# A change to a kernel

A Trainium2 kernel in Tile. Each change is traced through the code before it is run; then its result is given, and at the end why.

## The inputs

From the reference program:

~~~python
D_MODEL = 1024
BATCH = 1
SEQ = 512
DEPTH = 1
PLE_DIM = 256
RMS_EPS = 1e-6
ROPE_THETA = 10000.0
RET_HEADS = 8
RET_DK = D_MODEL // RET_HEADS
RET_DV = 2 * RET_DK
RET_CHUNK = 128
RET_QK_W = RET_HEADS * RET_DK
RET_V_W = RET_HEADS * RET_DV
NSA_HEADS = 16
NSA_GROUPS = 2
NSA_HPG = NSA_HEADS // NSA_GROUPS
NSA_DH = 64
NSA_Q_W = NSA_HEADS * NSA_DH
NSA_KV_W = NSA_GROUPS * NSA_DH
NSA_GATE_W = 3 * NSA_HEADS
CMP_LEN = 32
CMP_STRIDE = 16
CMP_HIDDEN = 256
SEL_BLOCK = 64
SEL_TOPN = 8
WINDOW = 512
NSA_QBLOCK = 64
FORCE_SCORE = 1e6
NEG_INF = -1e30
MLP_HIDDEN = 4 * D_MODEL
IN_SPLITS = [RET_QK_W, RET_QK_W, RET_V_W, RET_V_W, NSA_Q_W] + [NSA_KV_W] * 6 + [NSA_GATE_W]
D_IN = sum(IN_SPLITS)
kernel_name = "hybrid_retention_nsa_gated_block"
_drawn_inputs = setup_inputs
def setup_inputs(seed: int = 0) -> dict:
    key = jax.random.key(seed)
    ks = jax.random.split(key, 24)
    nrm = lambda k, shape, fan_in: jax.random.normal(k, shape, jnp.float32) * (fan_in ** -0.5)
    gain = lambda k, shape: 1.0 + 0.02 * jax.random.normal(k, shape, jnp.float32)
    L = DEPTH
    offs = jax.random.randint(ks[2], (BATCH, 1), 0, 1024, dtype=jnp.int32)
    return {
        "x": jax.random.normal(ks[0], (BATCH, SEQ, D_MODEL), jnp.float32),
        "p": jax.random.normal(ks[1], (DEPTH, BATCH, SEQ, PLE_DIM), jnp.float32),
        "positions": offs + jnp.arange(SEQ, dtype=jnp.int32)[None, :],
        "norm_mix_g": gain(ks[3], (L, D_MODEL)),
        "w_in": nrm(ks[4], (L, D_MODEL, D_IN), D_MODEL),
        "ret_gn_g": gain(ks[5], (L, RET_V_W)),
        "w_ret_o": nrm(ks[6], (L, RET_V_W, D_MODEL), RET_V_W),
        "cmp_pe_k": 0.1 * jax.random.normal(ks[7], (L, CMP_LEN, NSA_DH), jnp.float32),
        "cmp_k_w1": nrm(ks[8], (L, CMP_LEN * NSA_DH, CMP_HIDDEN), CMP_LEN * NSA_DH),
        "cmp_k_w2": nrm(ks[9], (L, CMP_HIDDEN, NSA_DH), CMP_HIDDEN),
        "cmp_pe_v": 0.1 * jax.random.normal(ks[10], (L, CMP_LEN, NSA_DH), jnp.float32),
        "cmp_v_w1": nrm(ks[11], (L, CMP_LEN * NSA_DH, CMP_HIDDEN), CMP_LEN * NSA_DH),
        "cmp_v_w2": nrm(ks[12], (L, CMP_HIDDEN, NSA_DH), CMP_HIDDEN),
        "w_nsa_o": nrm(ks[13], (L, NSA_Q_W, D_MODEL), NSA_Q_W),
        "w_merge_gate": nrm(ks[14], (L, D_MODEL, 2 * D_MODEL), D_MODEL),
        "w_out": nrm(ks[15], (L, D_MODEL, D_MODEL), D_MODEL),
        "norm_mlp_g": gain(ks[16], (L, D_MODEL)),
        "w_mlp_up": nrm(ks[17], (L, D_MODEL, MLP_HIDDEN), D_MODEL),
        "w_mlp_down": nrm(ks[18], (L, MLP_HIDDEN, D_MODEL), MLP_HIDDEN),
        "norm_ple_g": gain(ks[19], (L, D_MODEL)),
        "w_ple_gate": nrm(ks[20], (L, D_MODEL, D_MODEL), D_MODEL),
        "w_ple_proj": nrm(ks[21], (L, PLE_DIM, D_MODEL), PLE_DIM),
        "norm_final_g": gain(ks[22], (D_MODEL,)),
    }
def setup_inputs(seed=0):
    import zlib
    import numpy as np
    out = dict(_drawn_inputs(seed))
    spreads = {}
    factors = {'norm_mix_g': 4.362,
     'ret_gn_g': 8.0,
     'cmp_pe_k': 22.559,
     'cmp_pe_v': 30.16,
     'norm_mlp_g': 12.611,
     'norm_ple_g': 200.0,
     'norm_final_g': 22.487,
     'w_ple_gate': 21.688,
     'p': 8.0,
     'w_ple_proj': 8.0}
    for name, (base, spread) in spreads.items():
        noise = np.random.default_rng([zlib.crc32(name.encode()), seed]).standard_normal(out[name].shape)
        drawn = base * np.exp(spread * noise) if base else spread * noise
        out[name] = __import__('jax').numpy.asarray(drawn.astype(out[name].dtype))
    for name, factor in factors.items():
        out[name] = (out[name] * factor).astype(out[name].dtype)
    return out
~~~

## The kernel

This version passes the check below. Parts that the changes do not touch are left out, as marked.

~~~python
from contextlib import ExitStack
import numpy as np
import concourse.bass as bass
import concourse.tile as tile
from concourse import mybir
F32 = mybir.dt.float32
F32R = mybir.dt.float32r
I32 = mybir.dt.int32
AF = mybir.ActivationFunctionType
ALU = mybir.AluOpType
AX = mybir.AxisListType
PSUM = bass.MemoryType.PSUM
P = 128
S = 512
D = 1024
KT = D // P
NH = 8
NQ = 4
# ... lines 19 to 27 left out
C_ID, C_CADD, C_C01 = 0, 128, 256
C_INVR, C_SGNR, C_INVN, C_SGNN = 288, 289, 291, 292
C_COLS = 294
G_MIX, G_MLP, G_PLE, G_GN = 0, 8, 16, 24
class Piece:
    def __init__(self, src, n=1024, width=512, keep=None, mark=0):
# ... lines 34 to 39 stand in the diff
        i = c0 // self.width
        c = slice(c0 - i * self.width, c1 - i * self.width)
        return self.hi[i][:, c], self.lo[i][:, c]
class Item:
    def __init__(self, cost, pe=None, post=None, parts=(), look=None, apart=False, eager=False):
        self.cost, self.pe, self.post, self.parts = cost, pe, post, tuple(parts)
        self.apart = apart
        self.eager = eager
        self.look = (4 - len(self.parts) if self.parts else 0) if look is None else look
def weave(a, b):
    ta, tb = sum(i.cost for i in a) or 1, sum(i.cost for i in b) or 1
    out, ca, cb = [], 0.0, 0.0
    a, b = list(a), list(b)
    while a or b:
        if not b or (a and ca / ta <= cb / tb):
            ca += a[0].cost
            out.append(a.pop(0))
        else:
            cb += b[0].cost
            out.append(b.pop(0))
    return out
class Op:
    def __init__(self, eng, cost, fn, deps=(), prio=0.0, take=(), give=()):
        self.eng, self.cost, self.fn, self.deps, self.prio = eng, cost, fn, [d for d in deps if d], prio
        self.take, self.give = tuple(take), tuple(give)
        self.end = None
def arrange(ops, rings):
    lag = {"pe": 0.2, "act": 0.15, "dve": 0.15, "pool": 0.15, "dma": 0.0}
    free = dict.fromkeys(lag, 0.0)
    ring = {tag: [] for tag in rings}
    slot, out = {}, []
# ... lines 71 to 93 left out
        op.end = free[op.eng] = t + op.cost
# ... lines 95 to 104 left out
def _layer_kernel(ctx, tc, a, out):
    nc = tc.nc
    pe, act, dve, pool, sp = nc.tensor, nc.scalar, nc.vector, nc.gpsimd, nc.sync
    ctx.enter_context(tc.manual_schedule())
    open_pools = {}
    P_ = {}
    def open_(name, **kw):
        g = tc.tile_pool(name=name, reuse_waits="tile", **kw)
        P_[name] = g.__enter__()
        open_pools[name] = g
        return P_[name]
    def close(*names):
        for n in names:
            open_pools.pop(n).__exit__(None, None, None)
    const = open_("const", bufs=1)
    wp = open_("wp", bufs=2)
    sm = open_("sm", bufs=2)
    dram = open_("dram", bufs=1, space=bass.MemoryType.DRAM)
    psp = open_("psp", bufs=1, space=PSUM)
    def bank(tag, shape=(P, S)):
        return psp.tile(list(shape), F32, tag=tag, name="ps_" + tag, bufs={"s": 2, "t": 2}.get(tag, 1))
    psp.tile([P, 2 * S], F32, tag="s", name="ps_s", bufs=2)
    order, pieces_ = [], []
    deferred = []
    done, issued = set(), [0]
    def issue(p):
# ... lines 131 to 142 stand in the diff
        if p.keep:
            return P_[p.keep].tile([P, c.stop - c.start], F32R, name=f"{tag}_{p.keep}_{p.mark}_{i}")
        return wp.tile([P, c.stop - c.start], F32R, tag=tag, name=tag, bufs=4)
    def split_part(p, i, low=True, eng=dve):
        if not p.width and p.keep:
            return
# ... lines 149 to 151 left out
        c = slice(i * p.width, min((i + 1) * p.width, p.n))
        if i not in p.hi:
            p.hi[i] = part_tile(p, i, c, "hi")
            act.activation(p.hi[i], p.raw[:, c], AF.Copy)
        if low and i not in p.lo:
            p.lo[i] = part_tile(p, i, c, "lo")
            eng.tensor_tensor(p.lo[i], p.raw[:, c], p.hi[i].bitcast(F32), op=ALU.subtract)
            if c.stop == p.n and not p.keep:
                used(p)
    def used(p):
        done.add(p)
        while issued[0] < len(pieces_) and (issued[0] < 3 or pieces_[issued[0] - 3] in done):
            issue(pieces_[issued[0]])
    def defer(fn):
        deferred.append(fn)
    def run(items):
        for it in items:
            order.extend(it.parts)
        for p, _ in order:
            if p not in pieces_ and not p.keep:
                pieces_.append(p)
        n = 0
        for it in items:
            for _ in it.parts:
                if not it.apart:
                    split(n)
                n += 1
            if it.pe:
                it.pe()
            for p, _ in it.parts:
                if not p.width and not p.keep:
                    used(p)
            if it.post and it.eager:
                it.post()
            ahead, j = it.look, n
            while ahead and j < len(order) and (order[j][0].raw is not None or order[j][0].keep):
                ahead -= bool(order[j][0].width)
                split(j, ahead > 0)
                j += 1
            if it.pe and it.cost > 0.25:
                for fn in [deferred.pop(0) for _ in range(len(deferred))]:
                    fn()
            if it.post and not it.eager:
                it.post()
    def mm3(ps, sh, sl, mh, ml, first, last):
        pe.matmul(ps, sh, mh, start=first, stop=False)
        pe.matmul(ps, sh, ml, start=False, stop=False)
        pe.matmul(ps, sl, mh, start=False, stop=last)
    def dense(tag, pieces, xs, post, nsub=2, off=0):
        st = {}
        get, nk = xs
        mats = [(pieces[(k + off) // 8], (k + off) % 8 * P, k) for k in range(nk)]
        its, seen = [], set()
        for part in np.array_split(np.arange(nk), nsub):
            mine = [mats[i] for i in part]
            new = []
            for p, c, _ in mine:
                for q in p.parts(c, c + P):
                    if q not in seen:
                        seen.add(q)
                        new.append(q)
            def go(mine=mine):
                if "ps" not in st:
                    st["ps"] = bank(tag)
                x = get()
                for p, c, k in mine:
                    mm3(st["ps"], *p.cols(c, c + P), *x[k], k == 0, k == nk - 1)
            fin = (lambda: post(st["ps"])) if part[-1] == nk - 1 else None
            its.append(Item(0.65 * len(mine), go, fin, new))
        return its
# ... lines 222 to 242 left out
    def parts(pool_, t, tag, name, late=False, **kw):
        hi = pool_.tile(list(t.shape), F32R, tag=tag + "h", name=name + "h", **kw)
        lo = pool_.tile(list(t.shape), F32R, tag=tag + "l", name=name + "l", **kw)
        act.activation(hi, t, AF.Copy)
        low = lambda: dve.tensor_tensor(lo, t, hi.bitcast(F32), op=ALU.subtract)
        if late:
            defer(low)
        else:
            low()
        return hi, lo
    T = {"blk": {}}
    cst = const.tile([P, C_COLS], F32, name="cst")
    gains = const.tile([P, 40], F32, name="gains")
    ident = cst[:, C_ID : C_ID + P]
    ident_r = const.tile([P, P], F32R, name="ident_r")
    mask_r = const.tile([P, 256], F32R, name="mask_r")
    ones = const.tile([P, 2], F32, name="ones")
# ... lines 260 to 265 stand in the diff
            for t in range(NQ):
                for i, acc in enumerate(accs):
                    pe.matmul(ps[:, 2 * t : 2 * t + 2], T[acc][:, t * P : (t + 1) * P], ones[:, 0:2], start=i == 0, stop=i == len(accs) - 1)
            T["ss"] = ps
        def after():
            v = sm.tile([P, NQ], F32, tag=tag + "v", name="v")
            dve.tensor_scalar(v, T["ss"][:, 0 : 2 * NQ].rearrange("p (t o) -> p t o", o=2)[:, :, 0], 1.0 / D, EPS, op0=ALU.mult, op1=ALU.add)
            T[tag] = rsqrt(v, NQ, tag)
        return Item(0.3, sums, after)
    def over_partitions(tag, dst):
        def go():
            T["bc"] = bank("t")
            for t in range(NQ):
                pe.matmul(T["bc"][:, t * P : (t + 1) * P], T[tag][:, t : t + 1].broadcast_to([P, P]), ident, start=True, stop=True)
        return Item(0.9, go, lambda: act.activation(dst(), T["bc"], AF.Copy))
    items = []
    add = items.append
    def tables():
        H = S // 2
        def angles():
            ang, kk, kh = T["tb"] = [*(P_["n1"].tile([P, S], F32, name=f"tb{i}") for i in range(2)), P_["nx"].tile([P, S], F32, tag="nr1", name="tb2")]
            dve.tensor_copy(kk[:, 0:H], T["pos_i"])
            for i, ci in enumerate((C_INVN, C_INVR)):
                dve.tensor_scalar_mul(ang[:, i * H : (i + 1) * H], kk[:, 0:H], cst[:, ci : ci + 1])
            dve.tensor_scalar(kk, ang, float(1.0 / (2 * np.pi)), MAGIC, op0=ALU.mult, op1=ALU.add)
            dve.tensor_scalar_add(kk, kk, -MAGIC)
        def turns_():
# ... lines 293 to 295 left out
            dve.tensor_tensor(kk, kk, kh, op=ALU.subtract)
        folds = [(c, x) for c in (TWO_PI_1, TWO_PI_2, TWO_PI_3) for x in (2, 1)]
        def folded(last):
            ang, kk, kh = T["tb"]
            for c, x in folds[3 * last : 3 * last + 3]:
                dve.scalar_tensor_tensor(ang, T["tb"][x], -c, ang, op0=ALU.mult, op1=ALU.add)
            if last:
                dve.tensor_scalar(ang, ang, -3.1415925, 3.1415925, op0=ALU.max, op1=ALU.min)
                act.activation(kk, ang, AF.Abs)
        def ends(n, name, cs, o):
            ang, kk, _ = T["tb"]
            s_ = slice(n * H, n * H + H)
# ... lines 308 to 323 left out
    def start():
# ... lines 325 to 334 left out
        nx = open_("nx", bufs=1, side="right")
# ... lines 336 to 357 left out
        T["acc"] = ap.tile([P, S], F32, name="acc")
# ... lines 359 to 363 left out
    def square_x(k):
        sq = T["acc"] if k == 0 else P_["a0"].tile([P, S], F32, tag="sq", name="sq", bufs=2)
        act.activation(sq, T["xT"][:, k, :], AF.Square)
        if k:
            dve.tensor_tensor(T["acc"], T["acc"], sq, op=ALU.add)
    add(Item(0, start))
    for nh in range(2):
        for t in range(NQ):
            def go(nh=nh, t=t):
                w = w_pp[nh]
                T["pp"] = bank("dvss"[t])
                q = slice(t * P, (t + 1) * P)
                for k in range(2):
                    mm3(T["pp"], T["p"][k][0][:, q], T["p"][k][1][:, q], *w.cols(k * S, (k + 1) * S), k == 0, k == 1)
            def post(nh=nh, t=t):
# ... lines 379 to 385 left out
                    dve.tensor_scalar_mul(sb, T["pp"], 0.5)
# ... lines 387 to 391 left out
            if (nh, t) == (0, 3):
                bc = over_partitions("n0", lambda: T["rb"])
# ... lines 394 to 408 left out
    def rope_nsa(ps, scale=1.0, add=True):
        t1 = P_["nx"].tile([P, S], F32, tag="nr1", name="nr1")
        t2 = P_["nx"].tile([P, S], F32, tag="nr2", name="nr2")
# ... lines 412 to 416 left out
        pool.tensor_tensor(t1, t1, t2, op=ALU.add)
# ... lines 418 to 427 left out
    for k in range(KT):
        add(Item(0, None, lambda k=k: make_h(k + 2) if k + 2 <= KT else None))
        def go(k=k):
            if k == 0:
                T["nv"] = [bank(x, (P, NV)) for x in ("d", "v", "s", "s")]
            w = w_nv[k // 3].cols(k % 3 * NV, (k % 3 + 1) * NV)
            for t in range(NQ):
                q = slice(t * P, (t + 1) * P)
                mm3(T["nv"][t], T["h"][k][0][:, q], T["h"][k][1][:, q], *w, k == 0, k == KT - 1)
        add(Item(1.5, go, post_nv if k == KT - 1 else None, w_nv[k // 3].parts(k % 3 * NV, (k % 3 + 1) * NV) if k > 1 else (), 2))
    def cmp_start():
        n1 = open_("n1", bufs=1)
# ... lines 440 to 454 left out
        p.raw = T["o_ret"][:, 2 * c : 2 * c + 2, :].rearrange("p a b -> p (a b)")
# ... lines 456 to 473 left out
    def post_kc(ps):
        t1 = rope_nsa(ps)
# ... lines 476 to 482 left out
        def post(ps):
            t1 = rope_nsa(ps, 0.125)
            defer(lambda: take(t1))
# ... lines 486 to 501 left out
    def compress(i):
        w1 = w_cmp[i]
        st = {}
        its = []
        for c2 in range(2):
            def go(c2=c2):
                if c2 == 0:
                    st["pc"] = bank("st"[i])
                for c in (2 * c2, 2 * c2 + 1):
                    for j in range(4):
                        jj = 4 * c + j
                        r0 = 64 * (j % 2)
                        pe.matmul(st["pc"][r0 : r0 + 62, 0:256], T["blk"][i][:, jj, 0:62], w1[c].raw[:, j * 256 : (j + 1) * 256], start=jj < 2, stop=jj >= 14)
# ... lines 515 to 523 left out
                dve.tensor_tensor(pc[0:62], pc[0:62], st["pc"][0:62, 0:256], op=ALU.add)
                pc = pc[0:62]
                sq = st["sq"] = n1.tile([64, 256], F32, tag="gl1", name="gl1")
# ... lines 527 to 530 left out
        def gelu():
            sq = st["sq"]
# ... lines 533 to 578 left out
    def rope_ret(h, which):
        def post(ps):
            rw = P_["rw"]
            t1 = rw.tile([P, S], F32, tag="t1", name="rope1")
            t2 = rw.tile([P, S], F32, tag="t2", name="rope2")
            cos, sin = T["cos_r"], T["sin_r"]
            dve.tensor_tensor(t1, ps, cos, op=ALU.mult)
            dve.tensor_tensor(t2[0:64], ps[64:128], sin[64:128], op=ALU.mult)
            dve.tensor_tensor(t2[64:128], ps[0:64], sin[0:64], op=ALU.mult)
            dve.tensor_tensor(t1, t1, t2, op=ALU.add)
            R[h][which] = parts(rw, t1, "r" + which, "r" + which, late=True)
        return post
    def head_dense(h):
        its = []
# ... lines 593 to 595 left out
        for e in range(2):
            def post_g(ps, e=e):
                th = P_["rw"].tile([P, S], F32, tag="t3", name="th")
# ... lines 599 to 613 left out
        for k2 in range(4):
            def go(k2=k2):
                if k2 == 0:
                    R[h]["pv"] = [bank("d", (P, 2, 256)), bank("v", (P, 2, 256))]
                if k2 == 2:
                    R[h]["dec"] = P_["rw"].tile([P, S], F32, tag="dec", name="dec")
                    sp.dma_start(R[h]["dec"], a["decay"][h])
                for t in range(NQ):
                    q = slice(t * P, (t + 1) * P)
                    for k in (2 * k2, 2 * k2 + 1):
                        w = wv[k // 4].cols(k % 4 * 256, (k % 4 + 1) * 256)
                        mm3(R[h]["pv"][t // 2][:, t % 2, :], T["h"][k][0][:, q], T["h"][k][1][:, q], *w, k == 0 and t % 2 == 0, k == KT - 1 and t % 2 == 1)
# ... lines 626 to 629 left out
    def head_core(h):
        r = R[h]
        r["in"] = []
        its = []
        def inner(m2):
            def go():
                r["pi"] = [bank("t"), bank("t")]
                for i in range(2):
                    mb = 2 * m2 + i
                    c = slice(mb * P, (mb + 1) * P)
                    (qh, ql), (kh, kl) = r["q"], r["k"]
                    mm3(r["pi"][i][:, : S - mb * P], kh[:, c], kl[:, c], qh[:, mb * P :], ql[:, mb * P :], True, True)
            def post():
                for i in range(2):
                    mb = 2 * m2 + i
                    n = S - mb * P
                    t = P_["rw"].tile([P, S], F32, tag="t4", name="inn", bufs=2)
                    dve.tensor_tensor(t[:, :n], r["pi"][i][:, :n], r["dec"][:, :n], op=ALU.mult)
                    r["in"].append(parts(P_["rw"], t[:, :n], f"in{mb}", "in", late=True))
            return Item(0.8, go, post)
        its += [inner(0), inner(1)]
        def go():
            po = r["po"] = bank("s", (P, NQ, 256))
            vh, vl = r["v"]
            for nb in range(NQ):
                for mb in range(nb + 1):
                    ih, il = r["in"][mb]
                    c = slice((nb - mb) * P, (nb - mb + 1) * P)
                    mm3(po[:, nb, :], ih[:, c], il[:, c], vh[:, mb, :], vl[:, mb, :], mb == 0, mb == nb)
        def post():
# ... lines 660 to 669 left out
            on = r["on"] = P_["rw"].tile([P, NQ, 256], F32, tag="on", name="on")
# ... lines 671 to 691 left out
        its.append(Item(0.9, turn, gated, eager=h == NH - 1))
        return its
    def ret_out(pr):
        its = []
        for n2 in range(KT // 2):
            p = Piece(a["w_ret_o"][pr, n2])
            for i in range(2):
                n = 2 * n2 + i
                def post(ps, n=n):
                    o = T["o_ret"][:, n, :]
                    if pr == 0:
                        act.activation(o, ps, AF.Copy)
                    else:
                        dve.tensor_tensor(o, ps, o, op=ALU.add)
                its += dense("dv"[i], [p], (lambda: R[2 * pr]["ret"] + R[2 * pr + 1]["ret"], 4), post, 1, off=4 * i)
        return its
    def mixed(dense_items, core_items, at=(2, 4, 5, 8)):
        o, core, n = [], dict(zip(at, core_items)), 0
        for it in dense_items:
            o.append(it)
            if it.cost > 2:
                n += 1
                if n in core:
                    o.append(core.pop(n))
        return o + list(core.values())
    d0 = head_dense(0)
    sil0, g0, v0, qk0 = d0[0], d0[1:5], d0[5:9], d0[9:13]
    c1, c0 = compress(1), compress(0)
    tb = table_items
    block_items = lambda i: [Item(0, None, lambda g=g: blocks(i, (g,))) for g in range(2)]
    b1, b0 = block_items(1), block_items(0)
# ... lines 723 to 730 stand in the diff
        if h % 2 == 0:
            items += ret_out(h // 2 - 1)
    q_cat = [None] * 4
    def q_rope(quad, pr, ps):
        st = {}
        def turn():
            st["t"], st["t2"] = rope_nsa(ps(), add=False)
        def both():
            pool.tensor_tensor(st["t"], st["t"], st["t2"], op=ALU.add)
        def hi():
            if pr == 0:
                q_cat[quad] = P_["q"].tile([P, 4, S], F32R, tag="q", name="qcat")
            for o in range(2):
                r_ = slice(64 * o, 64 * o + 64)
                act.activation(q_cat[quad][r_, 2 * pr + o, :], st["t"][r_], AF.Copy)
        def lo():
            for o in range(2):
                r_ = slice(64 * o, 64 * o + 64)
                o_ = slice(64 * (1 - o), 64 * (1 - o) + 64)
                qc = q_cat[quad][:, 2 * pr + o, :]
                pool.tensor_tensor(qc[o_], st["t"][r_], qc[r_].bitcast(F32), op=ALU.subtract)
        return turn, both, hi, lo
    def q_items(i, tag):
        def post(ps):
            turn, both, hi, lo = q_rope(i // 2, i % 2, lambda: ps)
            turn()
            both()
            defer(lambda: (hi(), lo()))
# ... lines 759 to 763 left out
    def att_start():
        close("rt")
        nf = open_("nf", bufs=1, side="right")
# ... lines 767 to 772 left out
    class Unit:
        def __init__(self, quad, qt):
            self.quad, self.qt, self.g = quad, qt, quad // 2
            self.qs = slice(qt * P, (qt + 1) * P)
            self.nk = (qt + 1) * P
            self.blocks = [(kb, br) for kb in range(qt + 1) for br in range(2)]
            if qt == 3:
                self.spans, self.base = [(0, 512, 32), (512, 1024, 544)], 0
            else:
                self.spans, self.base = [(224, 512, 0)] + ([(512, 512 + 256 * qt, 288)] if qt else []), 256
            self.t, self.pt = {}, {}
# ... lines 784 to 845 left out
        def scale(self, i):
# ... lines 847 to 888 left out
        def ops(self, index, q_ready, before):
# ... lines 890 to 895 left out
            cols = sum(hi - lo for lo, hi, _ in self.spans)
            tag = f"pr{qt}"
            s, mx, ex = [], [], []
            for j in range(4):
                first = j == 0
# ... lines 901 to 909 left out
            scale = [op("pool", 1.0, lambda i=i: self.scale(i), [gated]) for i in range(nb)]
# ... lines 911 to 913 left out
            last = op("pe", 0.22, self.out_c, [lc], take=["v"], give=[("pch", hc)])
            first, t = last, tc_
            for i in range(nb):
# ... lines 917 to 919 left out
                last = op("pe", 0.43, lambda i=i: self.out(i), [lo, last], give=[("pth", hi), ("ptl", lo)])
# ... lines 921 to 923 left out
    def fill_ops(p, prio, post):
# ... lines 925 to 929 left out
        raw = op("dma", 3.5, None, take=["raw"])
# ... lines 931 to 934 left out
        last = None
        for k, it in enumerate(dense("d", [p], hs, lambda ps: st.update(ps=ps), 8)):
            i = k // 4
            last = op("pe", 0.65, it, [los[i], last], take=["d"] * (k == 0), give=[("hi", his[i]), ("lo", los[i])] * (k % 4 == 3))
            if k == 0:
                first = last
        post(op, lambda: st["ps"], last, first)
        return out
    def gate_ret(n, prio):
        o = lambda: T["o_ret"][:, n, :]
        def post(op, ps, last, first):
            th = op("act", 0.48, lambda: act.activation(ps(), ps(), AF.Tanh, scale=0.5), [last])
            op("dve", 0.66, lambda: dve.scalar_tensor_tensor(o(), ps(), 1.0, o(), op0=ALU.add, op1=ALU.mult), [th], give=[("d", first)])
        return fill_ops(Piece(a["w_merge_gate"][n]), prio, post)
    th = {}
    def gate_nsa(n, prio):
        def tanh(ps):
            th[n] = P_["th"].tile([P, S], F32, tag="th", name="th")
            act.activation(th[n], ps(), AF.Tanh, scale=0.5)
        def post(op, ps, last, first):
            op("act", 0.48, lambda: tanh(ps), [last], give=[("d", first)])
# ... lines 956 to 958 left out
    def q_fill(i, prio):
        quad, pr = i // 2, i % 2
        def post(op, ps, last, first):
            rope, both, hi, lo = q_rope(quad, pr, ps)
            r = op("dve", 2.0, rope, [last], take=["nr"], give=[("d", first)])
            x = op("pool", 1.25, both, [r])
            h = op("act", 1.04, hi, [x], take=["q"] * (pr == 0))
            if pr == 0:
                q_taken[quad] = h
            q_done[quad].append(op("pool", 2.46, lo, [h], give=[("nr", r)]))
        return fill_ops(Piece(a["w_nsa"][4 + i]), prio, post)
    units = [Unit(quad, qt) for quad in range(4) for qt in (0, 3, 2, 1)]
    fill = [gate_ret(n, at) for n, at in enumerate((6.5, 18, 7.5, 18, 11, 1.5, 15.5, 1))]
    fill += [gate_nsa(n, at) for n, at in enumerate((15, 10, -2))]
    fill += [q_fill(4 + n, at) for n, at in enumerate((-1.5, 4.5, 4.5, 8.5))]
    for quad in (0, 1):
        q_taken[quad] = Op("dma", 0.0, None, take=["q"])
    ops = [q_taken[0], q_taken[1]] + sum(fill, [])
    scored, turned = {}, None
    for i, u in enumerate(units):
# ... lines 979 to 981 left out
    for quad, s_ in scored.items():
        ops.append(Op("dma", 0.0, None, s_, give=[("q", q_taken[quad])]))
    rings = {"s": 2, "t": 2, "v": 1, "d": 1, "pth": 2, "ptl": 2, "pch": 1, "ol": 1, "raw": 3, "hi": 4, "lo": 4, "nr": 1, "q": 2}
    rings.update({f"pr{qt}": 1 for qt in range(NQ)})
    ops = arrange(ops, rings)
    for i, op in enumerate(ops):
        if isinstance(op.fn, Item):
            op.fn.apart, op.fn.look, op.fn.cost = True, 0, 0
            add(op.fn)
        elif op.fn:
            add(Item(0, op.fn))
        if i == len(ops) - 12:
            add(Item(0, look=2))
    ms = []
# ... lines 996 to 1003 stand in the diff
    def next_bank():
        turn_[0] += 1
        return BANKS[turn_[0] % len(BANKS)]
    add(Item(0, merge_start))
    def nsa_parts(quad):
        for p in range(2):
            T["nsa_p"].append(parts(P_["np"], T["nsa"][quad][:, p, :], f"n{quad}{p}", "np"))
    def gate_items(n):
        def post(ps):
            th[n] = P_["mw"].tile([P, S], F32, tag="th", name="th", bufs=3 + 2)
            act.activation(th[n], ps, AF.Tanh, scale=0.5)
        return dense(next_bank(), [Piece(a["w_merge_gate"][8 + n])], hs, post)
    def merge_items(n):
        def post_m(ps):
            t = P_["mw"].tile([P, S], F32, tag="t", name="mt")
            dve.scalar_tensor_tensor(t, th[n], 1.0, ps, op0=ALU.add, op1=ALU.mult)
            dve.tensor_tensor(t, t, T["o_ret"][:, n, :], op=ALU.add)
            hi = P_["mp"].tile([P, S], F32R, name=f"m_hi{n}")
            lo = P_["mp"].tile([P, S], F32R, name=f"m_lo{n}")
            act.activation(hi, t, AF.Copy, scale=0.5)
            dve.scalar_tensor_tensor(lo, t, 0.5, hi.bitcast(F32), op0=ALU.mult, op1=ALU.subtract)
            ms.append((hi, lo))
        return dense(next_bank(), [Piece(a["w_nsa_o"][n])], (lambda: T["nsa_p"], KT), post_m)
    for q, it in enumerate(gate_items(3) + gate_items(3 + 1)):
        items += [it, Item(0, None, lambda q=q: nsa_parts(q))]
    for n in range(KT):
        items += merge_items(n)
# ... lines 1031 to 1049 stand in the diff
        else:
            sq = P_["ew"].tile([P, S], F32, tag="sq", name="sq")
            act.activation(sq, x, AF.Square)
            dve.tensor_tensor(T[acc], T[acc], sq, op=ALU.add)
    for n in range(KT):
        def load_x(n=n):
            T["xs", n] = P_["ew"].tile([P, S], F32, tag="xs", name="xs")
# ... lines 1057 to 1114 stand in the diff
    def turn_x(t, f2):
        f = slice(f2 * S, (f2 + 1) * S)
        def go():
# ... lines 1118 to 1138 stand in the diff
            act.activation(sq[:, : c1 - c0], x(), AF.Square, accum_out=T["ss2"][:, t, col : col + 1])
            if gained_:
                pool.tensor_tensor(x(), x(), T["gf"][:, f], op=ALU.mult)
        return gate_, take, square
    def deliver(t, cols):
        st = {}
        def factors():
            ss = T["ss2"][:, t, :]
            v = sm.tile([P, 1], F32, tag="fv", name="fv")
            dve.tensor_scalar(v, ss[:, 0:1], 1.0 / D, EPS, op0=ALU.mult, op1=ALU.add)
            for c in range(1, cols):
                dve.scalar_tensor_tensor(v, ss[:, c : c + 1], 1.0 / D, v, op0=ALU.mult, op1=ALU.add)
            st["r"] = rsqrt(v, 1, "fn")
        def scaled():
# ... lines 1153 to 1166 stand in the diff
    def ple(nh, t, k, ps, c0=0, c1=S):
        kk = k % 2
        w = w_pg[nh][k // 2].cols(kk * S + c0, kk * S + c1)
        mm3(ps[:, : c1 - c0], T["gx"][k][0][:, t * P : (t + 1) * P], T["gx"][k][1][:, t * P : (t + 1) * P], *w, k == 0, k == KT - 1)
    first = []
    for k in range(KT):
        for t in range(NQ):
            def go(k=k, t=t):
                if k == t == 0:
                    for i, x in enumerate(("d", "v", "s", "s")):
                        pw[0, i] = bank(x)
                ple(0, t, k, pw[0, t])
            first.append(Item(0.65, go, None, [(w_pg[0][k // 2], k % 2)] if t == 0 else ()))
            if k > 1 and t % 2:
                first.append(Item(0.0, None, lambda i=2 * (k - 2) + t // 2: split_part(w_pg[1][i // 2], i % 2, True, pool)) if 2 * (k - 2) + t // 2 < 8 else Item(0))
    turns = [turn_x(t, f2) for f2 in range(2) for t in range(NQ)]
    items += weave(first[:16], turns[:4])
    items += [token_rstd(("acc2",), "n2"), Item(0, None, rhalf)]
    items += weave(first[16:], turns[4:])
    behind = []
    f_ = [finish(t, 0, S, lambda t=t: pw[0, t], 0) for t in range(NQ)]
    behind.append(f_[0][0])
# ... lines 1189 to 1192 left out
    for t in range(NQ):
        for c0, c1 in ([(0, S)] if t < NQ - 1 else [(0, S // 2), (S // 2, S)]):
            for k2 in range(4):
                def go(t=t, c0=c0, c1=c1, k2=k2):
                    if k2 == 0:
                        pw[1, t, c0] = bank(next(banks))
                    for k in (2 * k2, 2 * k2 + 1):
                        ple(1, t, k, pw[1, t, c0], c0, c1)
# ... lines 1201 to 1245 left out
def layout(x, p, positions, norm_mix_g, w_in, ret_gn_g, w_ret_o, cmp_pe_k, cmp_k_w1, cmp_k_w2, cmp_pe_v, cmp_v_w1, cmp_v_w2,
# ... lines 1247 to 1249 left out
    col = np.cumsum([0, 1024, 1024, 2048, 2048, 1024] + [128] * 6 + [48])
# ... lines 1251 to 1254 left out
    def cols(v):
        return v.reshape(-1, P).T
# ... lines 1257 to 1285 left out
        "w_mlp_up": _tiles(w_mlp_up[0])[0],
# ... lines 1287 to 1304 left out
~~~

## The check

Each version is built for the chip and then run in the instruction-level simulator with its race detector on. The run must end, and the outputs must be finite and agree with the reference within bounds. A version can fail by a data race, a semaphore race, a deadlock, NaN or inf, wrong values, a read of memory that it has not written, or a refusal by the build. The simulator fills memory that was never written with NaN and refuses most reads of bytes that still belong to an earlier tile. Tile gives a tile its slot at its first write; tiles of one tag take their slots in the order in which the code first writes them, while other ready work may be reordered; a deadlock over slots is found when the kernel is built. The race detector takes semaphore waits and drains, with what follows from them, as order. Queue order serves between TensorE's matmuls and transposes, except in the row-tile case below; on another engine it does not order a compute instruction's write after an earlier compute instruction's read, whatever the distance. It also counts as data races, when nothing orders them, two engines on one PSUM bank and 32-partition quadrant, reads included; two matmuls from different row tiles of one tiling mode into one bank and quadrant; and two Pool instructions in which different Q7 cores both read or both write the same 16 partitions, the cores being counted from each operand's start partition. A wait on an engine's compute instruction covers its earlier compute instructions. Most reads of SBUF or PSUM bytes last written under another tensor's name are refused, padding included.

## Change 1, to the kernel above

~~~diff
--- before.py
+++ after.py
@@ -34,6 +34,13 @@
         self.src, self.n, self.width = src, n, width
         self.keep, self.mark = keep, mark
         self.raw, self.hi, self.lo = None, {}, {}
+    def load(self, sp):
+        if isinstance(self.src, list):
+            for i, x in enumerate(self.src):
+                w = self.n // len(self.src)
+                sp.dma_start(self.raw[:, i * w : (i + 1) * w], x)
+        else:
+            sp.dma_start(self.raw, self.src)
     def parts(self, c0=0, c1=None):
         return [(self, i) for i in range(c0 // self.width, -(-(c1 or self.n) // self.width))] if self.width else [(self, 0)]
     def cols(self, c0, c1):
@@ -131,12 +138,12 @@
         if p.keep:
             if p.raw is None:
                 p.raw = P_[p.keep].tile([P, p.n], F32, name=f"raw_{p.keep}_{p.mark}")
-                sp.dma_start(p.raw, p.src)
+                p.load(sp)
         elif p.raw is None:
             assert pieces_[issued[0]] is p
             issued[0] += 1
             p.raw = wp.tile([P, p.n], F32, tag="raw", name="raw", bufs=3)
-            sp.dma_start(p.raw, p.src)
+            p.load(sp)
     def split(n, low=True, eng=dve):
         split_part(*order[n], low, eng)
     def part_tile(p, i, c, tag):
@@ -260,6 +267,14 @@
     half_pi = const.tile([P, 1], F32, name="half_pi")
     gate = const.tile([P, NQ, 48], F32, name="gate")
     pp_dram = dram.tile([P, NQ, D], F32, name="pp_dram")
+    w_up = a["w_mlp_up"].rearrange("(q i) k (j c) -> i j q k c", i=2, j=2)
+    sums = {x: dram.tile([16, P, S], F32, name=f"sum_{x}") for x in ("s1", "s2", "s3", "s4")}
+    def sum_steps(q):
+        d = {x: t[q].rearrange("q k c -> (q k) c") for x, t in sums.items()}
+        w = lambda i, j: w_up[i, j, q]
+        t = {x: t[q] for x, t in sums.items()}
+        todo = [("s1", w(1, 1), False), ("s3", w(0, 0), False), ("s1", w(1, 0), True), ("s3", w(1, 0), True), ("s2", w(0, 0), False), ("s2", t["s1"], True), ("s4", w(0, 1), False), ("s4", t["s2"], True)]
+        return [lambda x=x, src=src, add_=add_: pool.dma_start(t[x], src, **(dict(accum_op=ALU.add, max_dma_last_dim=4 * S) if add_ else {})) for x, src, add_ in todo]
     def token_rstd(accs, tag):
         def sums():
             ps = bank("t")
@@ -723,8 +738,17 @@
     items += [vc[0], tb[0], vc[1], Item(0, lambda: close("a0")), Item(0, ret_start), tb[1], v0[0], tb[2], v0[1], tb[3], v0[2], tb[4], b1[0]]
     items += [v0[3], tb[5], b1[1], Item(0, None, round_consts), kc[0], tb[6], kc[1], tb[7], ks[0], c1[0], ks[1], kw[0], c1[1], kw[1], c1[2], b0[0]]
     items += [sil0, g0[0], b0[1], g0[1], c1[3], g0[2], c0[0], g0[3], c1[4], c0[1], qk0[0], c0[2], qk0[1], c0[3], qk0[2], qk0[3], c0[4]]
+    folds_ = sum((sum_steps(slice(i, i + 2)) for i in range(0, 16, 2)), [])
+    def among(its, steps):
+        o, n = [], 0
+        for i, it in enumerate(its):
+            o.append(it)
+            while n < len(steps) * (i + 1) // len(its):
+                o.append(Item(0, None, steps[n]))
+                n += 1
+        return o
     for h in range(1, NH):
-        its = mixed(head_dense(h), head_core(h - 1))
+        its = among(mixed(head_dense(h), head_core(h - 1)), folds_[64 * (h - 1) // 7 : 64 * h // 7])
         if h == 1:
             its.append(Item(0, lambda: close("n1")))
         items += its
@@ -996,8 +1020,8 @@
     def merge_start():
         close("aw", "q", "kv")
         T["nsa_p"] = []
+        open_("mp", bufs=1)
         open_("np", bufs=1)
-        open_("mp", bufs=1, side="right")
         open_("mw", bufs=2, side="right")
     BANKS = ("d", "v", "t", "t", "s", "s")
     turn_ = [2]
@@ -1031,19 +1055,65 @@
         if n + 3 + 2 < KT:
             items += gate_items(n + 3 + 2)
     def out_start():
-        close("mw", "np", "oret")
-        xp = open_("xp", bufs=1)
+        close("mw", "np", "th", "nf", "nx", "h")
+        xp = open_("xp", bufs=1, side="right")
         T["x1"] = [xp.tile([P, S], F32, name=f"x1_{n}") for n in range(KT)]
-        T["gx"] = [(xp.tile([P, S], F32R, name=f"gx_hi{n}"), xp.tile([P, S], F32R, name=f"gx_lo{n}")) for n in range(KT)]
-        T["rb1"] = xp.tile([P, S], F32, name="rb1")
-        open_("ew", bufs=2)
+        T["rb2"] = xp.tile([P, S], F32, name="rb2")
+        T["gt"] = {}
+        for k in range(KT // 2):
+            for i in range(4):
+                T["gt"][i, k] = [xp.tile([P, S], F32R, tag=f"gt{x}{i}{k}", name="gt") for x in "hl"]
+        T["gf32"] = {}
+        open_("gp", bufs=1)
+        open_("ew", bufs=2, side="right")
     add(Item(0, out_start))
-    def gained(n, g, acc):
-        hi, lo = T["gx"][n]
+    SEVEN = ("x00", "x10", "x11", "t1", "t2", "t3", "t4")
+    def seventh(x, k):
+        i = SEVEN.index(x)
+        hi, lo = T["gt"][i // 2, k]
+        c = slice(i % 2 * (S // 2), i % 2 * (S // 2) + S // 2)
+        return hi[:, c], lo[:, c]
+    def taken(x, k, v, sign=1.0):
+        hi, lo = seventh(x, k)
+        act.activation(hi, v, AF.Copy, scale=sign)
+        if sign == 1.0:
+            defer(lambda: dve.tensor_tensor(lo, v, hi.bitcast(F32), op=ALU.subtract))
+        else:
+            defer(lambda: dve.scalar_tensor_tensor(lo, v, sign, hi.bitcast(F32), op0=ALU.mult, op1=ALU.subtract))
+    def combined(n, g):
         x = T["x1"][n]
-        gc = gains[:, g + n : g + n + 1]
-        act.activation(hi, x, AF.Copy, scale=gc)
-        dve.scalar_tensor_tensor(lo, x, gc, hi.bitcast(F32), op0=ALU.mult, op1=ALU.subtract)
+        H = S // 2
+        k = n % 4
+        if n < 4:
+            t = T["gf32"][k] = P_["gp"].tile([P, S], F32, name=f"gf{k}")
+            act.activation(t, x, AF.Copy, scale=gains[:, g + n : g + n + 1])
+            taken("x00", k, t[:, :H])
+            def differ():
+                d = T["gd", k] = P_["gp"].tile([P, H], F32, name=f"gd{k}")
+                dve.tensor_tensor(d, t[:, :H], t[:, H:], op=ALU.subtract)
+                taken("t1", k, d)
+            differ()
+            return
+        t = P_["ew"].tile([P, S], F32, tag="t1", name="gf")
+        act.activation(t, x, AF.Copy, scale=gains[:, g + n : g + n + 1])
+        t0, d = T["gf32"][k], T["gd", k]
+        taken("x10", k, t[:, :H])
+        taken("x11", k, t[:, H:])
+        dve.tensor_tensor(d, d, t[:, H:], op=ALU.add)
+        taken("t2", k, d, -1.0)
+        dve.tensor_tensor(t0[:, H:], t[:, H:], t0[:, H:], op=ALU.subtract)
+        taken("t3", k, t0[:, H:])
+        dve.tensor_tensor(t0[:, :H], d, t[:, :H], op=ALU.subtract)
+        taken("t4", k, t0[:, :H])
+    def gained(n, g, acc, seven=False):
+        x = T["x1"][n]
+        if seven:
+            combined(n, g)
+        else:
+            hi, lo = T["gx"][n]
+            gc = gains[:, g + n : g + n + 1]
+            act.activation(hi, x, AF.Copy, scale=gc)
+            dve.scalar_tensor_tensor(lo, x, gc, hi.bitcast(F32), op0=ALU.mult, op1=ALU.subtract)
         if n == 0:
             T[acc] = P_["ew"].tile([P, S], F32, tag="acc", name="acc")
             act.activation(T[acc], x, AF.Square)
@@ -1057,58 +1127,115 @@
             sp.dma_start(T["xs", n], a["xT"][:, n, :])
         def post_x(ps, n=n):
             dve.tensor_tensor(T["x1"][n], ps, T["xs", n], op=ALU.add)
-            gained(n, G_MLP, "acc1")
+            gained(n, G_MLP, "acc1", True)
         add(Item(0, load_x))
         items += dense(next_bank(), [Piece(a["w_out"][n])], (lambda: ms, KT), post_x)
-    gxs = (lambda: T["gx"], KT)
     hid = {}
-    def up(hf, i):
-        def post(ps):
-            t = P_["ew"].tile([P, S], F32, tag="t1", name="relu")
-            dve.scalar_tensor_tensor(t, ps, 0.0, T["rb1"], op0=ALU.max, op1=ALU.mult)
-            hi = P_["hid"].tile([P, S], F32R, tag=f"hh{i}", name="hh")
-            lo = P_["hid"].tile([P, S], F32R, tag=f"hl{i}", name="hl")
-            act.activation(hi, t, AF.Square)
-            dve.tensor_tensor(t, t, t, op=ALU.mult)
-            dve.tensor_tensor(lo, t, hi.bitcast(F32), op=ALU.subtract)
-            hid[hf, i] = hi, lo
-        return dense(("d", "v", "s", "s")[i % 4], [Piece(a["w_mlp_up"][16 * hf + i])], gxs, post)
+    H = S // 2
+    class UpPair:
+        def __init__(self, q):
+            self.q = q
+            self.w = {"m1": w_up[0, 0, q], "m2": w_up[0, 1, q], "p4": w_up[1, 1, q], "p5": sums["s1"][q], "p6": sums["s2"][q], "p7": sums["s3"][q], "p3": sums["s4"][q]}
+        def product(self, name, piece, col):
+            ps_, x, first = {"p5": ("b", "t1", True), "m1": ("a", "x00", True), "m2": ("c", "x10", True), "p6": ("a", "t2", False), "p3": ("b", "x11", False),
+                             "p7": ("a", "t3", False), "p4": ("a", "t4", False)}[name]
+            end = {"m1": True, "p5": True}.get(name, True)
+            def go():
+                if first:
+                    tag = {"a": "dv"[self.q % 2], "b": "t", "c": "s"}[ps_]
+                    setattr(self, ps_, bank(tag, (P, H)))
+                ps = getattr(self, ps_)
+                for k in range(4):
+                    mm3(ps, *piece.cols(col + k * P, col + k * P + P), *seventh(x, k), first and k == 0, end and k == 3)
+            return Item(1.4, go, getattr(self, "after_" + name, None), piece.parts(col, col + S))
+        def after_p5(self):
+            self.s5 = P_["ew"].tile([P, H], F32, tag="sq", name="s5")
+            act.activation(self.s5, self.b, AF.Copy)
+        def after_m1(self):
+            self.s = P_["ew"].tile([P, S], F32, tag="xs", name="s12")
+            act.activation(self.s[:, :H], self.a, AF.Copy)
+        def after_m2(self):
+            self.r0 = P_["ew"].tile([P, S], F32, tag="t1", name="r0")
+            dve.tensor_tensor(self.r0[:, :H], self.c, self.s[:, :H], op=ALU.add)
+        def after_p6(self):
+            act.activation(self.s[:, H:], self.a, AF.Copy)
+        def after_p3(self):
+            dve.tensor_tensor(self.r0[:, H:], self.b, self.s[:, H:], op=ALU.add)
+            self.squares(0, self.r0)
+        def after_p7(self):
+            self.r1 = P_["ew"].tile([P, S], F32, tag="acc", name="r1")
+            dve.tensor_tensor(self.r1[:, H:], self.a, self.s5, op=ALU.add)
+        def after_p4(self):
+            dve.tensor_copy(self.r1[:, :H], self.a)
+            self.squares(1, self.r1)
+        def squares(self, i, t):
+            n = 2 * (self.q % 8) + i
+            hi = P_["hid"].tile([P, S], F32R, tag=f"hh{n}", name="hh")
+            lo = P_["hid"].tile([P, S], F32R, tag=f"hl{n}", name="hl")
+            dve.scalar_tensor_tensor(t, t, 0.0, t, op0=ALU.min if i else ALU.max, op1=ALU.mult)
+            act.activation(hi, t, AF.Copy)
+            defer(lambda: dve.tensor_tensor(lo, t, hi.bitcast(F32), op=ALU.subtract))
+            hid[self.q // 8, n] = hi, lo
+    def ups(hf):
+        qs = [UpPair(8 * hf + i) for i in range(8)]
+        order_ = [("p5", 0), ("m1", 0), ("p5", 1), ("m1", 1)]
+        for i in range(8):
+            order_ += [("m2", i), ("p6", i)] + [("p4", i - 1)] * (i > 0) + [("p3", i), ("p7", i)]
+            if i + 2 < 8:
+                order_ += [("p5", i + 2), ("m1", i + 2)]
+        order_.append(("p4", 7))
+        assert len(order_) == 56
+        out_ = []
+        for i in range(0, 56, 2):
+            pc = Piece([qs[q].w[x] for x, q in order_[i : i + 2]])
+            out_ += [qs[q].product(x, pc, c * S) for c, (x, q) in enumerate(order_[i : i + 2])]
+        return out_
     def down(hf, n):
         def post(ps):
             x = T["x1"][n]
-            dve.tensor_tensor(x, ps, x, op=ALU.add)
+            t = P_["ew"].tile([P, S], F32, tag="t1", name="dn")
+            dve.tensor_tensor(t, ps, T["rb2"], op=ALU.mult)
+            dve.tensor_tensor(x, x, t, op=ALU.add)
             if hf == 1:
+                if n == 0:
+                    T["gx"] = [tuple(P_["xp"].tile([P, S], F32R, tag=f"gt{x}{i % 4}{i // 4}", name="gx") for x in "hl") for i in range(KT)]
                 gained(n, G_PLE, "acc2")
         ps_ = [Piece(a["w_mlp_down"][hf, n, c]) for c in range(2)]
         return dense(("d", "v", "s", "s")[n % 4], ps_, (lambda: [hid[hf, i] for i in range(16)], 16), post, 4)
-    bc = over_partitions("n1", lambda: T["rb1"])
-    ups = [up(0, i) for i in range(16)]
-    posts = []
-    for u in ups[:2]:
-        posts.append(u[-1].post)
-        u[-1].post = None
+    def over_squared():
+        it = over_partitions("n1", lambda: T["rb2"])
+        it.post = lambda: act.activation(T["rb2"], T["bc"], AF.Square)
+        return it
     def mlp_start():
-        close("mp", "th", "nf", "nx", "h")
-        fp = open_("fp", bufs=1, side="right")
-        T["ppf"] = fp.tile([P, NQ, D], F32, name="pp")
+        close("gp", "mp", "oret")
+        fp = open_("fp", bufs=1)
         T["gf"] = fp.tile([P, D], F32, name="gf")
-        T["x2t"] = fp.tile([P, NQ, D], F32, name="x2t")
         T["ss2"] = fp.tile([P, NQ, 3], F32, name="ss2")
-        open_("hid", bufs=1, side="right")
+        open_("hid", bufs=1)
     def load_pp():
-        sp.dma_start(T["ppf"], pp_dram)
+        xp = P_["xp"]
+        free = [f"gt{x}{i}{k}" for k in (2, 3) for i in range(4) for x in "hl"]
+        T["x2"] = [xp.tile([P, S], F32R, tag=free[i], name="x2t").bitcast(F32) for i in range(8)]
+        T["pp8"] = [xp.tile([P, S], F32R, tag=free[8 + i], name="ppx").bitcast(F32) for i in range(8)]
+        for i in range(8):
+            sp.dma_start(T["pp8"][i], pp_dram[:, i // 2, i % 2 * S : i % 2 * S + S])
         sp.dma_start(T["gf"], a["norm_final_g"].broadcast_to([P, D]))
+    def x2(t, c0, c1):
+        i = c0 // S
+        return T["x2"][2 * t + i][:, c0 - i * S : c1 - i * S]
+    def pp(t, c0, c1):
+        i = c0 // S
+        return T["pp8"][2 * t + i][:, c0 - i * S : c1 - i * S]
     add(Item(0, mlp_start))
-    items += ups[0] + [token_rstd(("acc1",), "n1")] + ups[1]
-    items += [bc, ups[2][0], Item(0, None, posts[0]), ups[2][1], ups[3][0], Item(0, None, posts[1]), ups[3][1]]
-    items += sum(ups[4:], [])
+    u0 = ups(0)
+    items += u0[:8] + [token_rstd(("acc1",), "n1")] + u0[8:16] + [over_squared()] + u0[16:]
     items += sum((down(0, n) for n in range(KT)), [])
-    add(Item(0, load_pp))
-    items += sum((up(1, i) for i in range(16)), [])
-    items += sum((down(1, n) for n in range(KT)), [])
+    items += ups(1)
+    dn = [down(1, n) for n in range(KT)]
+    items += dn[0] + [Item(0, load_pp)] + sum(dn[1:], [])
     def ple_start():
         close("hid")
-        open_("fw", bufs=1, side="right")
+        open_("fw", bufs=1)
         for p in w_pg[1]:
             issue(p)
     add(Item(0, ple_start))
@@ -1118,21 +1245,21 @@
             T["xt"] = bank("t")
             for k in range(4):
                 pe.transpose(T["xt"][:, k * P : (k + 1) * P], T["x1"][4 * f2 + k][:, t * P : (t + 1) * P], ident)
-        return Item(0.44, go, lambda: dve.tensor_tensor(T["x2t"][:, t, f], T["xt"], T["ppf"][:, t, f], op=ALU.add))
+        return Item(0.44, go, lambda: dve.tensor_tensor(x2(t, f.start, f.stop), T["xt"], pp(t, f.start, f.stop), op=ALU.add))
     def rhalf():
         T["rh"] = sm.tile([P, NQ], F32, tag="rh", name="rh")
         dve.tensor_scalar_mul(T["rh"], T["n2"], 0.5)
     pw = {}
     def finish(t, c0, c1, ps, col, gained_=True):
         f = slice(c0, c1)
-        x = lambda: T["x2t"][:, t, f]
+        x = lambda: x2(t, c0, c1)
         st = {}
         def gate_():
             st["th"] = P_["ew"].tile([P, S], F32, tag="t1", name="pth")
             act.activation(st["th"][:, : c1 - c0], ps(), AF.Tanh, scale=T["rh"][:, t : t + 1])
         def take():
             th = st["th"][:, : c1 - c0]
-            dve.tensor_tensor(th, th, T["ppf"][:, t, f], op=ALU.mult)
+            dve.tensor_tensor(th, th, pp(t, c0, c1), op=ALU.mult)
             dve.tensor_tensor(x(), x(), th, op=ALU.add)
         def square():
             sq = P_["ew"].tile([P, S], F32, tag="sq", name="sq")
@@ -1153,14 +1280,14 @@
             r = st["r"]
             o = P_["fw"].tile([P, D], F32, tag="o", name="o", bufs=4)
             rows = slice(t * P, (t + 1) * P)
-            act.activation(o[:, 0:S], T["x2t"][:, t, 0:S], AF.Copy, scale=r[:, 0:1])
+            act.activation(o[:, 0:S], x2(t, 0, S), AF.Copy, scale=r[:, 0:1])
             (act if cols == 3 else sp).dma_start(out[rows, 0:S], o[:, 0:S])
             if cols == 3:
                 c = S + S // 2
-                dve.tensor_scalar_mul(o[:, S:c], T["x2t"][:, t, S:c], r[:, 0:1])
-                dve.scalar_tensor_tensor(o[:, c:], T["x2t"][:, t, c:], r[:, 0:1], T["gf"][:, c:], op0=ALU.mult, op1=ALU.mult)
+                dve.tensor_scalar_mul(o[:, S:c], x2(t, S, c), r[:, 0:1])
+                dve.scalar_tensor_tensor(o[:, c:], x2(t, c, D), r[:, 0:1], T["gf"][:, c:], op0=ALU.mult, op1=ALU.mult)
             else:
-                dve.tensor_scalar_mul(o[:, S:], T["x2t"][:, t, S:], r[:, 0:1])
+                dve.tensor_scalar_mul(o[:, S:], x2(t, S, D), r[:, 0:1])
             sp.dma_start(out[rows, S:], o[:, S:])
         return factors, scaled
     w_pg = [[Piece(a["w_ple_gate"][nh, c], keep="fw" if nh else None, mark=c) for c in range(4)] for nh in range(2)]
~~~

### Trace

1. The diff in order.
- `Piece.load` splits a load when `src` is a list, and `issue` calls it.
- `w_up`, DRAM tiles `s1` to `s4` and `sum_steps` add plain and accumulating Pool DMAs, spread by `among` over heads 1 to 7.
- `mp` moves to the left side. `out_start` closes more pools, then opens `xp` (tags `gt..`, `rb2`), `gp` and `ew`.
- `combined`, `seventh` and `taken` build seven half-width operands.
- `UpPair` and `ups` replace `up`, using PSUM tags `d`/`v` (a), `t` (b) and `s` (c).
- `down` scales by `rb2`, and `over_squared` writes `rb2`.
- `load_pp`, `x2` and `pp` reuse `gt` tags for the late tensors, and `turn_x`, `finish` and `deliver` read through them.

2. `load`: a list has two sources, so w = 512, and each goes to one half of `raw`. `w_up[i, j, q]` is [128, 512]. The tile source is [32, 128, 1024], so q = 16, and j takes the first or last four k tiles. The shapes fit.

3. DMA sums: the steps give s1 = W11 + W10, s3 = W00 + W10, s2 = W00 + s1 and s4 = W01 + s2. Each plain write precedes its accumulate on a tracked DRAM tile. There are 8 × 8 = 64 steps, and slices `64 * (h - 1) // 7` to `64 * h // 7` for h = 1..7 cover 0 to 64. `s1` is complete in issue order before `s2` reads it. The Trainium skill's DMA page says queue order does not order such DMAs and a completion wait is needed. Those waits are generated from the tile accesses, not by hand. Nothing printed defeats them.

4. Is the algebra right? With B00, B01 the token halves of the first contraction half and B10, B11 those of the second:
- `t1` = B00 - B01.
- `t2` = -(B00 - B01 + B11), through sign -1.
- `t3` = B11 - B01.
- `t4` = B00 - B01 + B11 - B10.

These are Winograd's forms with row 1 of W negated. m1 + m2 gives row 0 of the first half, and m1 + p6 + p5 + p3 gives row 0 of the second. m1 + p6 + p7 + p4 and m1 + p6 + p7 + p5 give minus row 1. `squares` uses `ALU.min` for i = 1, and (min(t, 0))·t is the square of the relu of -t. The row scale moves out of the square as `rb2`, the square of the broadcast `n1`. The values hold.

5. Deferred reads: `taken` defers the `lo` subtraction, reading `d` and `t0` in pool `gp`. For n = 7 the post runs after `for fn in [deferred.pop(0)...]`, so its four subtractions are still pending. The next item is `Item(0, mlp_start)`, whose cost 0 does not meet `it.cost > 0.25`, and it runs `close("gp", "mp", "oret")`. The subtractions for `t2`, `t3` and `t4` with k = 3 are then traced after the first `ups` product, reading tiles of a closed pool. Their bytes may lie in the new `fp` or `hid` range. `hid` is first written at p3 of pair 0 and `gf` much later, so the bytes may still be intact. How the builder treats a read after close is not printed. This stays a possible fault, not a certain one.

6. Space after `mlp_start`, in KiB:
- `xp`: 16 + 2 + 64 = 82.
- `ew`: four tags × 2 × 2 = 16.
- `wp`: 12 + 16 = 28.
- `hid`: 64.
- `fp`: about 4.
- `const`: about 4.

The sum is near 198 against about 208, so there is room.

7. `ups(0)` by hand. `order_` begins:
- 0 p5 q0, 1 m1 q0, 2 p5 q1, 3 m1 q1.
- 4 m2 q0, 5 p6 q0, 6 p3 q0, 7 p7 q0.
- 8 p5 q2, 9 m1 q2, 10 m2 q1, 11 p6 q1.
- 12 p4 q0, 13 p3 q1, 14 p7 q1, 15 p5 q3.

The length is 4 + 32 + 7 + 12 + 1 = 56, so the assert passes. The pieces pair 0-1, 2-3 and so on. The last piece is (p7 q7, p4 q7).

8. Tag of accumulator a: `tag = {"a": "dv"[self.q % 2], ...}`. Pair 0 takes `d`, pair 1 takes `v`, pair 2 takes `d` again. `bank` gives `bufs={"s": 2, "t": 2}.get(tag, 1)`, so `d` has one slot. Does pair 0 finish with `d` before pair 2 first writes it? Pair 2's a is allocated and first written at index 9 (`"m1": ("a", "x00", True)`). Pair 0's a is written again at index 12 (`"p4": ("a", "t4", False)`), and read there by `dve.tensor_copy(self.r1[:, :H], self.a)`. So the first matmul of m1 q2 needs the slot that is released only after p4 q0 and its copy.

9. Can p4 q0 overtake? `ctx.enter_context(tc.manual_schedule())` is on, and the matmuls are issued in item order. The Trainium skill's TensorE page says only LDWEIGHTS is pulled ahead and matmuls stay in program order. The p4 q0 matmuls stand behind the m1 q2 matmul on the same queue, and the latter waits for their tile. That closes a cycle. Middle trip i = 3: m1 q5 (tag `v`) precedes p4 q3 (tag `v`), placed in trip 4. The pattern repeats for every pair through q7. The last p4 q7 is fine, as nothing follows in its half.

10. Tag `t`, two slots. b of pair q lives from p5 to the read in `after_p3`. Indices 0 and 2 take both slots, and p3 q0 at index 6 frees one. `token_rstd` after `u0[:8]` takes the free one, and its post reads it before p5 q2. At the end of `u0[8:16]`, index 13 has freed b of pair 1, but index 15 has started b of pair 3, while b of pair 2 waits for p3 q2. Then `[over_squared()]` does `T["bc"] = bank("t")` and writes it. Both slots are held by pairs 2 and 3, whose p3 products come in `u0[16:]`, behind it. This is a second cycle over slots.

11. Tag `s`: c is written and read within m2, so two slots suffice. `ew` tags: `xs` for pair 2 is first written after p3 q0 has read pair 0's. `acc` for r1 of pair 1 comes after `token_rstd` has read `acc1`. `t1` holds r0 only from m2 to the subtraction that `squares` defers. None adds a cycle.

12. PSUM bits: p6, p7 and p4 use `start` false in a bank that m1 wrote. No other matmul starts in that bank while pair q holds it, so the sums would add. `after_m1` reads between groups under a tracked dependency. Nothing fails here.

13. Late buffers: `load_pp` uses tags with k in (2, 3), which are 16 tags for 8 + 8 tiles. `gx` uses k in (0, 1), also 16. `ups(1)` is the last reader of the operands and precedes both. `x2(t, S, c)` and `x2(t, c, D)` stay within one 512-column tile. This closes.

14. Weighing: the slot cycle on `d` at m1 of pair 2 holds on every schedule, and the builder finds such a cycle while building. The `t` cycle at `over_squared` is equally certain but comes later. The read of `gp` tiles after close is traced earlier, and could be refused first if the builder objects, yet no printed line shows that. The forecast is a deadlock over PSUM slots, found at the build.

Verdict before the run: it deadlocks (chance of passing: 4 in 100).

### Result

The version deadlocked.

~~~text
DeadlockException: Deadlock detected!
Tile ps_d_8911 (needed by I-8912, InstMatmult from kernel.py::204) is waiting for a slot of tag 'd' of pool 'psp' (bufs=1); all of that tag's slots are held by ps_d_8728.
Tile raw_8966 (needed by I-8967, InstDMACopy from kernel.py::41) is waiting for a slot of tag 'raw' (without tag= or offset=, a tile's tag is its name) of pool 'wp' (bufs=3); all of that tag's slots are held by raw_8824, raw_8865, raw_8926.
If the tiles on a line above must be live at the same time, raise bufs= for their tag or give some of them another tag.
  line 1428, in kernel: with tile.TileContext(nc) as tc:
~~~

## Trying a fix

Steps 8 and 9: I-8912, the first matmul of m1 q2, wants `ps_d_8911`, while `ps_d_8728` of pair 0 awaits p4. The `raw` line follows from the stalled queue. Step 10 is the same slip on `t`. Each release must precede the next claim.

~~~diff
--- before.py
+++ after.py
@@ -1181,8 +1181,5 @@
         order_ = [("p5", 0), ("m1", 0), ("p5", 1), ("m1", 1)]
         for i in range(8):
-            order_ += [("m2", i), ("p6", i)] + [("p4", i - 1)] * (i > 0) + [("p3", i), ("p7", i)]
-            if i + 2 < 8:
-                order_ += [("p5", i + 2), ("m1", i + 2)]
-        order_.append(("p4", 7))
+            order_ += [("m2", i), ("p6", i), ("p3", i), ("p7", i)] + [("p5", i + 2)] * (i < 6) + [("p4", i)] + [("m1", i + 2)] * (i < 6)
         assert len(order_) == 56
         out_ = []
@@ -1229,5 +1226,5 @@
     add(Item(0, mlp_start))
     u0 = ups(0)
-    items += u0[:8] + [token_rstd(("acc1",), "n1")] + u0[8:16] + [over_squared()] + u0[16:]
+    items += u0[:8] + [token_rstd(("acc1",), "n1")] + u0[8:15] + [over_squared()] + u0[15:]
     items += sum((down(0, n) for n in range(KT)), [])
     items += ups(1)
~~~

p4 q now precedes m1 q+2, so `d` and `v` are freed first. `over_squared` falls after p7 q1 and before p5 q3, when only pair 2 holds a `t` slot. The count is 4 + 40 + 12 = 56, and the two-slot `ew` tags still suffice. Left open are the reads of `gp` tiles after its close, which tracing let through, and values the deadlock hid. Neither looks likely to fail. Chance of passing: 72 in 100.

The patched version stopped with an error in the simulator.

~~~text
RuntimeError: I-8810: start=False matmul into ps_d_8728 outside an open accumulation group in that PSUM bank (none started, already stopped, or the data belongs to another group): missing start=True?
~~~

### A second try, on top of the first

The build now passes, so the slot deadlock of the first try is gone; a fault it hid shows. I-8810 is a matmul with start=False into `ps_d_8728`, pair 0's tile of tag `d`. There m1 opens the group, and `end = {"m1": True, "p5": True}.get(name, True)` is true for every name, so its twelfth matmul stops it. p6 q0 then comes with `first` False and finds no open group. p7 and p4 would meet the same on a, and p3 on b after p5. That line of the change is the fault. Step 12 reckoned only with the written bits. A repair could be one group open across the copies, if the simulator accepts reads of it, or whole groups whose sums are added outside PSUM. The latter is taken, since nothing printed shows that the simulator accepts a read inside an open group.

~~~diff
--- before.py
+++ after.py
@@ -1140,5 +1140,4 @@
             ps_, x, first = {"p5": ("b", "t1", True), "m1": ("a", "x00", True), "m2": ("c", "x10", True), "p6": ("a", "t2", False), "p3": ("b", "x11", False),
                              "p7": ("a", "t3", False), "p4": ("a", "t4", False)}[name]
-            end = {"m1": True, "p5": True}.get(name, True)
             def go():
                 if first:
@@ -1147,5 +1146,5 @@
                 ps = getattr(self, ps_)
                 for k in range(4):
-                    mm3(ps, *piece.cols(col + k * P, col + k * P + P), *seventh(x, k), first and k == 0, end and k == 3)
+                    mm3(ps, *piece.cols(col + k * P, col + k * P + P), *seventh(x, k), k == 0, k == 3)
             return Item(1.4, go, getattr(self, "after_" + name, None), piece.parts(col, col + S))
         def after_p5(self):
@@ -1159,13 +1158,15 @@
             dve.tensor_tensor(self.r0[:, :H], self.c, self.s[:, :H], op=ALU.add)
         def after_p6(self):
-            act.activation(self.s[:, H:], self.a, AF.Copy)
+            dve.tensor_tensor(self.s[:, H:], self.a, self.s[:, :H], op=ALU.add)
         def after_p3(self):
             dve.tensor_tensor(self.r0[:, H:], self.b, self.s[:, H:], op=ALU.add)
+            dve.tensor_tensor(self.r0[:, H:], self.r0[:, H:], self.s5, op=ALU.add)
             self.squares(0, self.r0)
         def after_p7(self):
             self.r1 = P_["ew"].tile([P, S], F32, tag="acc", name="r1")
-            dve.tensor_tensor(self.r1[:, H:], self.a, self.s5, op=ALU.add)
+            dve.tensor_tensor(self.s[:, H:], self.a, self.s[:, H:], op=ALU.add)
+            dve.tensor_tensor(self.r1[:, H:], self.s[:, H:], self.s5, op=ALU.add)
         def after_p4(self):
-            dve.tensor_copy(self.r1[:, :H], self.a)
+            dve.tensor_tensor(self.r1[:, :H], self.a, self.s[:, H:], op=ALU.add)
             self.squares(1, self.r1)
         def squares(self, i, t):
~~~

Each product now opens and stops its own group of twelve matmuls. The second half of `s` holds m1 + p6 for p3, then m1 + p6 + p7 for p4, and both rows get the sums of step 4. `s` now lives until p4 q, still before m1 q+2 claims its `xs` slot, so two slots suffice. Each add reads one PSUM operand. The reads of `gp` after its close and the unmeasured error of the seven products remain the risks. Chance of passing: 77 in 100.

The patched version passed the check.

The run confirms that the new order builds, that twelve-matmul groups satisfy the check and that the values agree; it was not run on a chip. The patch cures the deadlock, giving up accumulation in PSUM across products and the later place of p4. "Each add reads one PSUM operand" is false: the adds of `self.s5` read none. The patch leaves `deferred` unemptied before `close("gp", "mp", "oret")`; emptying it there would remove those reads, though the passing run does not require it. No run tested the `over_squared` move alone.

## Why change 1 failed

The rule comes from the code and the first message: a one-slot tag cannot be first written again before its holder's last use, and TensorE issue follows the written order. Before the change, `up` filled one accumulator in one `dense` call and read it at that call's end, or, for the first two, after the first item of `ups[2]` and of `ups[3]`, so the next claim of its tag still came after the release, and `over_partitions` found `t` unused by the up products.

The second fault has its own rule, from the simulator's message: as `mm3` issues it here, a matmul with start=False needs an accumulation group that is open in its bank. `dense`, through which the old `up` ran, starts at k == 0 and stops at k == nk - 1, once per accumulator, and so keeps it. On the chip `last_mm` has no observable effect, as the Trainium skill's PSUM page states, so those later products would have added. For this fault only the checker objects, and the patch cures it for the check.

On a chip. The build stops while the instructions are being ordered, so no program exists and nothing reaches a chip.

The trace in hindsight. The forecast of a deadlock was right; steps 8 and 9 decided it. Step 5 is false in "its four subtractions are still pending": `combined` for n = 7 calls `taken` five times (`x10`, `x11`, `t2`, `t3`, `t4`), and three of those subtractions read `gp` tiles. The patched version leaves these reads and `close("gp", "mp", "oret")` as they were and passed, so the check accepts them here. Step 10's second cycle follows from the printed order, yet no run shows it alone. Step 12 is false for the check in "Nothing fails here": it weighed the written bits and not the stop flag, and the run after the first try refused the continued group.

To carry over. When a change interleaves products whose PSUM tiles stay in use at the same time, list for each PSUM tag every first write and last read in issue order, helper items placed between them included. Require the last read to come before the first write that reuses the slot. Then list the start and stop flag of every product: with matmuls issued as `mm3` does here, the check refuses a product that continues a sum after a stop, even where the chip would add it.
